# A change to a kernel

A Trainium2 kernel in raw Bass. Each change is traced through the code before it is run; then its result is given, and at the end why.

## The inputs

From the reference program:

~~~python
D_MODEL = 1024
BATCH = 1
SEQ = 1024
DEPTH = 1
DEC_BATCH = 8
DEC_SEQ = 1
PAST_LEN = 8192
PAGE_SIZE = 128
CHUNK = 128
A_WIDTH = D_MODEL
A_HEADS = 8
A_HEAD_DIM = A_WIDTH // A_HEADS
B_WIDTH = D_MODEL
B_GROUPS = 8
CONV_W = 3
FFN_HIDDEN = ((8 * D_MODEL // 3 + 255) // 256) * 256
EPS = 1e-6
IN_COLS = 2 * A_WIDTH + 3 * B_WIDTH + 2 * D_MODEL
SPLITS = (A_WIDTH, 2 * A_WIDTH, 2 * A_WIDTH + B_WIDTH, 2 * A_WIDTH + 2 * B_WIDTH,
          2 * A_WIDTH + 3 * B_WIDTH, 2 * A_WIDTH + 3 * B_WIDTH + D_MODEL)
kernel_name = "hybrid_sgu_shortconv_decoder_step"
_drawn_inputs = setup_inputs
def setup_inputs(seed: int = 0) -> dict:
    key = jax.random.key(seed)
    ks = jax.random.split(key, 24)
    f32 = jnp.float32
    nrm = lambda k, shape, s: (jax.random.normal(k, shape, f32) * s)
    gain = lambda k, shape: (1.0 + 0.05 * jax.random.normal(k, shape, f32))
    return {
        "x_prompt": nrm(ks[0], (BATCH, SEQ, D_MODEL), 1.0),
        "x_sample": nrm(ks[1], (DEC_BATCH, DEC_SEQ, D_MODEL), 1.0),
        "state_conv": nrm(ks[2], (DEPTH, DEC_BATCH, CONV_W - 1, B_WIDTH), 0.5),
        "mix_pre_g": gain(ks[3], (DEPTH, D_MODEL)),
        "mix_post_g": gain(ks[4], (DEPTH, D_MODEL)),
        "w_in": nrm(ks[5], (DEPTH, D_MODEL, IN_COLS), D_MODEL ** -0.5),
        "sgu_ln_g": gain(ks[6], (DEPTH, A_WIDTH)),
        "sgu_ln_b": nrm(ks[7], (DEPTH, A_WIDTH), 0.02),
        "w_s": nrm(ks[8], (DEPTH, A_HEADS, CHUNK, CHUNK), CHUNK ** -0.5),
        "b_s": 1.0 + nrm(ks[9], (DEPTH, A_HEADS, CHUNK), 0.1),
        "conv_w": nrm(ks[10], (DEPTH, CONV_W, B_WIDTH), CONV_W ** -0.5),
        "w_a_out": nrm(ks[11], (DEPTH, A_WIDTH, D_MODEL), A_WIDTH ** -0.5),
        "w_b_out": nrm(ks[12], (DEPTH, B_WIDTH, D_MODEL), B_WIDTH ** -0.5),
        "w_o": nrm(ks[13], (DEPTH, D_MODEL, D_MODEL), D_MODEL ** -0.5),
        "ffn_pre_g": gain(ks[14], (DEPTH, D_MODEL)),
        "ffn_post_g": gain(ks[15], (DEPTH, D_MODEL)),
        "w_gate": nrm(ks[16], (DEPTH, D_MODEL, FFN_HIDDEN), D_MODEL ** -0.5),
        "w_up": nrm(ks[17], (DEPTH, D_MODEL, FFN_HIDDEN), D_MODEL ** -0.5),
        "w_down": nrm(ks[18], (DEPTH, FFN_HIDDEN, D_MODEL), FFN_HIDDEN ** -0.5),
    }
def setup_inputs(seed=0):
    import zlib
    import numpy as np
    out = dict(_drawn_inputs(seed))
    spreads = {}
    factors = {'sgu_ln_b': 2.875}
    for name, (base, spread) in spreads.items():
        noise = np.random.default_rng([zlib.crc32(name.encode()), seed]).standard_normal(out[name].shape)
        drawn = base * np.exp(spread * noise) if base else spread * noise
        out[name] = __import__('jax').numpy.asarray(drawn.astype(out[name].dtype))
    for name, factor in factors.items():
        out[name] = (out[name] * factor).astype(out[name].dtype)
    return out
~~~

## The kernel

This version passes the check below. Parts that the changes do not touch are left out, as marked.

~~~python
from contextlib import ExitStack
import numpy as np
import concourse.bass as bass
from concourse import mybir
D = 1024
SEQ = 1024
NS = 8
KT = D // 128
FFN = 2816
EPS = 1e-6
CS = 258
CP = 260
TOK = 4 * CS
MP = KT // 2
J = FFN // 256
COL_U, COL_V, COL_B, COL_C, COL_X, COL_RA, COL_RB = (i * D for i in range(7))
X, Y, Z, W = 0, 1, 2, 3
PBANK = [Z, W, Y, X, Z, Y, X]
PLAIN_BANK = [Z, W, Y, X]
SLOT_A = [7, 5, 6, 0, 4, 1, 2, 3]
# ... lines 21 to 31 stand in the diff
FIRST_HALF_EVEN = (0, 2, 1, 3)
QORDER = {0: (1, 0, 3, 2), 1: (0, 1, 2, 3), B_A: FIRST_HALF_EVEN}
QORDER.update({b: (1, 3, 0, 2) for b in range(B_B, B_F + 2)})
QORDER.update({b: FIRST_HALF_EVEN for b in (B_D, B_D + MP, B_D + 2 * MP)})
both, only = slice(0, 2), (slice(0, 1), slice(1, 2))
RUNS = [(b, both) for b in range(B_F)]
RUNS += [(B_F, only[0]), (B_UP0, only[0]), (B_F, only[1]), (B_UP0, only[1])]
RUNS += [(b, both) for b in range(B_F + 2, B_END - 1)]
RUNS += [(B_END - 1, only[0]), (B_END - 1, only[1])]
R_LAST = len(RUNS) - 2
BASE, FIRST_RUN, LAST_RUN, SIDX = [0], {}, {}, []
for r, (b, _) in enumerate(RUNS):
    BASE.append(BASE[-1] + (4 if b in QORDER else 7))
    FIRST_RUN.setdefault(b, r)
    LAST_RUN[b] = r
    SIDX.append((SIDX[-1] if SIDX else 0) + (b not in QORDER))
BY_ACT = (0, 1, B_F, B_D)
PL_ACT, PL_DVE = [0], [0]
for b, _ in RUNS:
    PL_ACT.append(PL_ACT[-1] + 4 * (b in QORDER and b in BY_ACT))
    PL_DVE.append(PL_DVE[-1] + 4 * (b in QORDER and b not in BY_ACT))
HI_AT, SUM_BASE = [0], [0]
for b in range(B_END):
    HI_AT.append(HI_AT[-1] + (4 if b in QORDER else 7))
    SUM_BASE.append(SUM_BASE[-1] + (0 if b in QORDER else 4))
STAGE = [RAW_SLOT[b] + 1 if b in RAW_SLOT else b % 2 for b in range(B_END)]
LOADS = [STAGE[:b + 1].count(STAGE[b]) for b in range(B_END)]
def done(run, i):
    return BASE[run] + i + 1
def used(b, pos):
    run = LAST_RUN[b]
    if b not in QORDER:
        return done(run, pos)
    return done(run, max(i for i, n in enumerate(QORDER[b]) if n // 2 == pos // 2))
def places(b):
    if b == B_UP0:
        return [3, 4, 5, 6]
    return [0, 1, 2, 3] if b in QORDER else list(range(7)) if B_UP0 < b < B_D else TURNED
def freed(b, pos):
    place = places(b)[pos]
    if b == B_F + 2:
        return used(B_UP0, place - 3) if place >= 3 else done(FIRST_RUN[B_F], 0)
    if b - 1 in QORDER and place >= 4:
        return BASE[FIRST_RUN[b - 1]]
    return used(b - 1, places(b - 1).index(place))
def lo_at(b, pos):
    return HI_AT[b] + 1 + (pos if b in QORDER else LO_ORDER.index(pos))
def kps(b):
    n = max(b - B_D, 0) // MP
    return K_FIRST[n + 1] - K_FIRST[n] if b >= B_D else MP
def ht_set(j):
    return (1, 0)[j] if j < 2 else j
def slots_of(b):
# ... lines 85 to 91 stand in the diff
O_LOADS = [0, 2, 1, 3, 4, 5, 6, 7]
O_TILES = [2, 3, 8, 0, 1, 6, 7, 4, 5]
O_BANK = [4, 2, 0] * 3
O_SLOT = {1: 5, 3: 7, 5: 4, 7: 6}
O_RING = {2: 4, 4: 0, 6: 2}
P_OUT, P_CONV, P_LN = 0, KT, 4 * KT
P_ROWS = 5 * KT
def build(nc, x_prompt, x_sample, state_conv, mix_pre_g, mix_post_g, w_in, sgu_ln_g, sgu_ln_b, w_s,
# ... lines 100 to 103 left out
    MUL, ADD, SUB = ALU.mult, ALU.add, ALU.subtract
    AX = mybir.AxisListType.X
    x1_dram = nc.dram_tensor("x1_dram", [9, 128, D], f32, kind="Internal").ap()
    ob_dram = nc.dram_tensor("ob_dram", [4, 128, 2, MP, CS], f32, kind="Internal").ap()
    ra_dram = nc.dram_tensor("ra_dram", [MP, 128, 4, 2, CS], f32, kind="Internal").ap()
    rb_dram = nc.dram_tensor("rb_dram", [MP, 128, 4, 2, CS], f32, kind="Internal").ap()
# ... lines 110 to 112 left out
    with ctx:
# ... lines 114 to 131 left out
        tp_f = [at(f"tp_f{s}", tp_at + s * slot_bytes, [128, 2, 2, MP, CP]) for s in range(8)]
        wv_hi_t = at("wv_hi_t", tp_at + slot_bytes, [128, KT, D], f32r)
        wv_lo_t = at("wv_lo_t", tp_at + slot_bytes + KT * D * 4, [128, KT, D], f32r)
# ... lines 135 to 137 left out
        gv = at("gv", g_at, [128, KT, D])
        mix_s = at("mix_s", g_at + KT * D * 4, [128, KT, NS])
# ... lines 140 to 146 left out
        res = [at(f"res{n}", stage_at[1] + 4096 * n, [128, D]) for n in range(2)]
# ... lines 148 to 150 left out
        x1n_rows = at("x1n_rows", sb_at, [128, D])
# ... lines 152 to 154 left out
        x_rows = [at(f"x_rows{n}", ring_at + 4096 * n, [128, D]) for n in range(2)]
        x_norm = [at(f"x_norm{n}", ring_at + 4096 * (2 + n), [128, D]) for n in range(2)]
        pre_gain = at("pre_gain", ring_at + 4096 * 4, [128, D])
        ws_rows = at("ws_rows", ring_at + 4096 * 5, [128, D])
        hist_rows = at("hist_rows", ring_at + 4096 * 6, [128, D])
        ln_g = at("ln_g", stage_at[1], [128, D])
        ln_b = at("ln_b", stage_at[1] + 4096, [128, D])
        v_smp = at("v_smp", q_at, [128, D])
        ws_t = at("ws_t", q_at + 4 * CS * 4, [128, D])
# ... lines 164 to 186 left out
        def slot_f(s, part, gs=both, kp=slice(0, MP)):
            return tp_f[s][:, part, gs, kp, 0:CS]
# ... lines 189 to 192 left out
        def quarter(n, k_odd, m_odd):
            return stage[n][:, k_odd::2, 128 * m_odd:128 * m_odd + 128]
        def piece(s, part, gg):
            return tp_f[s][:, part, gg].rearrange("p k c -> p (k c)")[:, 0:D]
# ... lines 197 to 205 left out
        x1_late = [at(f"x1_late{n}", stage_at[0] + n * 4096, [128, D]) for n in range(2)]
# ... lines 207 to 231 left out
        stage_r = at("stage_r", stage_at[0], [128, 2, D], f32r)
        stage_f = at("stage_f", stage_at[0], [128, 2, D])
# ... lines 234 to 236 left out
        for m, s in O_SLOT.items():
            w_o_hi[m], w_o_lo[m], w_o_raw[m] = (t.rearrange("p k c -> p (k c)")[:, 0:D]
                                                for t in (tp[:, s, 0, 1], tp[:, s, 1, 1], tp_f[s][:, 1, 1]))
# ... lines 240 to 244 left out
                          for part in range(2))
            return tuple(w[:, 0:128 * kp].rearrange("p (k c) -> p k c", c=128) for w in (hi, lo))
        def raw_part(b, pos, kp=MP):
            n = STAGE[b]
            k_odd, m_odd = divmod(pos, 2)[::-1] if b in QORDER else {0: (0, 0), 2: (1, 0), 6: (1, 1)}[pos]
            if b in RAW_SLOT:
# ... lines 251 to 257 stand in the diff
        def y_event(e):
            if e < 4:
                return divmod(QORDER[B_D + 2 * MP][e], 2) + (both,)
            a, b = ((0, 0), (1, 1), (0, 1), (1, 0))[e % 4]
            if e < 12:
                return 2 * (e // 4) + a, b, both
# ... lines 264 to 280 left out
        raw_in = {b: sem(f"raw_in{b}") for b in RAW_SLOT}
# ... lines 282 to 297 left out
        gate_ready = sem("gate_ready")
        q_saved = [sem(f"q_saved{n}") for n in range(4)]
# ... lines 300 to 303 left out
        o_full, o_sq, o_scaled, o_packed = sem("o_full"), sem("o_sq"), sem("o_scaled"), sem("o_packed")
# ... lines 305 to 319 left out
        def _(pe):
            def three(outs, w_h, w_l, x_h, x_l, first, last):
                ins = None
                for n, (w, x) in enumerate(((w_h, x_h), (w_h, x_l), (w_l, x_h))):
# ... lines 324 to 394 left out
            def half(r, i, pair, ready=None):
                b, gs = RUNS[r]
                n = QORDER[b][i]
# ... lines 398 to 410 left out
            def bank_free(r, pair):
                b = RUNS[r][0]
                if b in QORDER:
# ... lines 414 to 477 left out
            for r in range(B_C, B_A):
                for p in range(7):
                    if r == B_RA + 2 and p == 1:
                        pe.wait_ge(tail_copied, 1)
                    product(r, p)
                    if r == B_RA + 1 and p == 5:
# ... lines 484 to 487 left out
            for i in range(4):
                bank_free(B_A - 1, PLAIN_BANK[i])
                half(B_A, i, PLAIN_BANK[i], lambda q: (a_lo, (2, 1, 3, 4)[q]))
            for r in range(B_A + 1, B_B):
                for p in range(7):
                    if r == B_A + 1 and p in (1, 3, 4, 6):
                        pe.wait_ge(tx_lo, (1, 3, 4, 6).index(p) + 5)
                    product(r, p)
            for r in range(B_B, B_F):
                for i in range(4):
                    bank_free(r - 1, PLAIN_BANK[i])
                    half(r, i, PLAIN_BANK[i], (lambda q: (b_lo, (3, 1, 4, 2)[q])) if r == B_B else None)
            def o_part(i, j, k):
# ... lines 501 to 513 left out
                if j == KT - 1:
                    ins.then_inc(o_full, 1)
# ... lines 516 to 525 left out
            for j, k in enumerate(O_LOADS):
# ... lines 527 to 530 left out
            for i in range(2, 9):
# ... lines 532 to 539 left out
                for j, k in enumerate(O_LOADS):
# ... lines 541 to 563 left out
            for r in range(r + 4, R_LAST):
                b = RUNS[r][0]
                if b in QORDER:
# ... lines 567 to 609 left out
            for n, u in enumerate(Y_ORDER):
# ... lines 611 to 619 left out
        def _(sp):
# ... lines 621 to 626 left out
            def wv_load(k):
                sp.dma_start(gv[:, k, :], w_in[0, 128 * k:128 * k + 128, COL_V:COL_V + D]).then_inc(wv_in[k], 16)
            def columns(weights, col, k0=0, n=KT):
                return weights[128 * k0:128 * k0 + 128 * n, col:col + 256].rearrange("(k p) c -> p k c", p=128)
            def load(b):
                if b < B_C:
                    src = columns(w_in[0], COL_U + 256 * b)
                elif b < B_RA:
                    src = columns(w_in[0], (COL_C, COL_X, COL_B)[(b - B_C) % 3] + 256 * ((b - B_C) // 3))
                elif b < B_A:
                    src = columns(w_in[0], (COL_RA, COL_RB)[(b - B_RA) // MP] + 256 * (b % MP))
                elif b < B_F:
                    src = columns((w_a_out, w_b_out)[(b - B_A) // MP][0], 256 * (b % MP))
                elif b < B_D:
                    src = columns((w_gate, w_up)[(b - B_F) % 2][0], 256 * ((b - B_F) // 2))
# ... lines 642 to 648 stand in the diff
                if b == B_F + 2:
                    sp.wait_ge(o_full, 9)
                elif b == B_F + 3:
                    sp.wait_ge(x1n_ready, 9)
                    sp.wait_ge(x1_saved, 16 * 9)
                elif b >= 2:
                    last = max(n for n in range(b) if STAGE[n] == STAGE[b])
                    sp.wait_ge(w_lo, HI_AT[last + 1])
                sp.dma_start(stage[STAGE[b]][:, 0:2 * kps(b), :], src).then_inc(stage_in[STAGE[b]], 16)
            x_load(0)
            wv_load(0)
            sp.dma_start(pre_gain[:, :], mix_pre_g[0:1, :].to_broadcast((128, D))).then_inc(pre_in, 16)
# ... lines 661 to 666 left out
            sp.dma_start(ln_g[0:NS, :], sgu_ln_g[0:1, :].to_broadcast((NS, D))).then_inc(ln_in, 16)
            sp.dma_start(ln_b[:, :], sgu_ln_b[0:1, :].to_broadcast((128, D))).then_inc(ln_in, 16)
# ... lines 669 to 674 left out
            sp.dma_start(mix_b[:, :, :].rearrange("p h i -> p (h i)"),
                         b_s[0:1].rearrange("a h i -> a (h i)").to_broadcast((128, D))).then_inc(mix_in, 16)
# ... lines 677 to 682 left out
            load(0)
# ... lines 684 to 688 left out
            load(1)
            load(2)
            for b in range(1, B_C + 1):
                load(b + 2)
            SPILL = (0, 3, 1, 2)
            for b in range(B_C + 1, B_RA):
                mp, kind = (b - B_C) // 3, (b - B_C) % 3
                if kind == 2:
                    for i, n in enumerate(SPILL):
# ... lines 698 to 714 stand in the diff
                        sp.wait_ge(pl_dve, PL_DVE[b - 1] + i + 1)
# ... lines 716 to 722 stand in the diff
                    ob_load(1)
                if b + 2 < B_F:
                    load(b + 2)
                if b == B_B - 1:
                    for i, n in enumerate((3, 0, 2)):
                        sp.wait_ge(prod_done, done(b, i))
                        ob_load(n)
                if b + 1 < B_F:
                    gate_load(b + 1)
            def o_load(m):
                if m == 0:
                    sp.wait_ge(w_lo, HI_AT[B_F - 1])
                elif m != 2:
                    sp.wait_ge(prod_done, done(B_F - 1, {1: 1, 3: 1, 4: 2, 5: 3, 6: 3, 7: 3}[m]))
# ... lines 737 to 751 left out
            sp.dma_start(pre2_gain, ffn_pre_g[0:1, :].to_broadcast((128, D)).rearrange("p (n c) -> p n c", n=2)).then_inc(pre2_in, 16)
            for m in O_LOADS:
                o_load(m)
            res_load(0)
            res_load(1)
            sp.wait_ge(pl_dve, PL_DVE[B_F])
            sp.dma_start(post_gain, mix_post_g[0:1, :].to_broadcast((128, D)).rearrange("p (n c) -> p n c", n=4)).then_inc(post_in, 16)
# ... lines 759 to 765 stand in the diff
            x1_save(8)
            load(B_F + 3)
            for i, n in enumerate(QORDER[B_UP0]):
                sp.wait_ge(pl_dve, PL_DVE[LAST_RUN[B_UP0]] + i + 1)
                sp.dma_start(hid_dram[n, 0, :, :, 0, :], q[:, n]).then_inc(hid_saved[n], 16)
            def spill_hidden(j, i):
                n = SPILL[i]
# ... lines 773 to 775 left out
            def spill_totals(j):
                k = max(k for k in range(3) if K_FIRST[k] <= j)
                for i, t in enumerate(HT_ORDER):
# ... lines 779 to 788 left out
            def total_load(n, t, free):
                sp.wait_ge(ht_saved[t], 16 * K_FIRST[n + 1])
                operand_load(n, ht_dram[t, n], total_in[t], t, free)
            EARLY = (B_D - 5, B_D + 1, B_D + MP + 1)
            for b in range(B_F + 2, B_END):
                last = b + 1 in (B_D, B_D + MP, B_D + 2 * MP)
                if b + 2 < B_END and not last:
                    load(b + 2)
                r, j, n = LAST_RUN[b], (b - B_F) // 2, (b + 1 - B_D) // MP
# ... lines 798 to 810 stand in the diff
                if last:
                    t_load(n, 3, done(r, 5))
# ... lines 813 to 818 stand in the diff
                    spill_totals(j)
                if b == B_F + 3:
                    sp.wait_ge(ft_sum, 4)
                    sp.wait_ge(f_lo, 8)
                    for n in range(4):
# ... lines 824 to 826 left out
                if b in EARLY:
                    n = EARLY.index(b)
                    t_load(n, 1, BASE[LAST_RUN[(B_UP0, B_D, B_D + MP)[n]] + 1])
# ... lines 830 to 847 left out
            sp.wait_ge(prod_done, done(LAST_RUN[B_D + 2 * MP], 3))
# ... lines 849 to 851 left out
            sp.wait_ge(w_lo, HI_AT[B_END - 1])
            x1_load(4)
            x1_load(5)
            sp.wait_ge(prod_done, done(R_LAST, 2))
            x1_load(6)
            x1_load(7)
            sp.wait_ge(prod_done, done(R_LAST, 5))
            x1_load(SAMPLES)
            for n, u in enumerate(Y_ORDER[:-1]):
                y_store(n, u, slice(0, D))
            y_store(8, 7, slice(0, 512))
            y_store(8, 7, slice(512, D))
# ... lines 864 to 868 left out
        def _(pool):
# ... lines 870 to 875 left out
            for part, (smp, ready) in enumerate(((smp_hi, xn_hi_done), (smp_lo, xn_lo_done))):
# ... lines 877 to 885 left out
            def rest(b, p):
                kp = kps(b)
                hi, lo = w_ring(b, p, kp)
                pool.wait_ge(w_hi, HI_AT[b] + p + 1)
                if b in QORDER or p in (0, 2, 6):
                    src = raw_part(b, p, kp)
                else:
                    src = ring(ring_f, b, p, kp)
                    pool.wait_ge(s_sum, SUM_BASE[b] + {1: 2, 3: 4, 4: 3, 5: 4}[p])
                pool.tensor_tensor(lo, src, hi.bitcast(f32), SUB).then_inc(w_lo, 1)
            def prepare(b):
                for p in range(4) if b in QORDER else LO_ORDER:
                    rest(b, p)
            for b in range(B_F):
                prepare(b)
            for i, m in enumerate(O_LOADS):
                pool.wait_ge(o_hi, i + 1)
                pool.tensor_tensor(w_o_lo[m], w_o_raw[m], w_o_hi[m].bitcast(f32), SUB).then_inc(o_lo, 1)
            for part, (smp, ready) in enumerate(((smp_hi, h_hi), (smp_lo, h_lo))):
# ... lines 905 to 910 left out
            prepare(B_UP0)
            def sum_square(e):
                if e not in FIRST_SQUARES:
                    m, b, gs = y_event(e)
                    n = squares_before(e)
                    pool.wait_ge(y_sq, e + 1)
                    if n:
                        pool.wait_ge(y_added, n)
                    total = ysum(b)[:, gs]
                    pool.tensor_tensor(total, total, ysq(n % 2)[:, gs], ADD).then_inc(y_added, 1)
            for b in range(B_F + 2, B_END):
                if b > B_D + 2 * MP:
                    e = 4 * (b - 1 - B_D - 2 * MP)
                    rest(b, 0)
# ... lines 925 to 933 stand in the diff
                    sum_square(e + 3)
                else:
                    prepare(b)
            for e in range(12, 20):
                sum_square(e)
# ... lines 939 to 943 left out
            for v in range(0, 18, 3):
# ... lines 945 to 949 left out
                pool.tensor_tensor(y, y, y_tmp[v // 3 % 2][0:rows, :], ADD).then_inc(y_pool, 1)
# ... lines 951 to 954 left out
        def total_rows(n, gg):
            return tp_f[SLOT_A[4 + n]][:, 1, gg, :, 0:256].rearrange("p k (h d) -> p k h d", h=2)
        def total_samples(n):
            return tp_f[SLOT_A[4 + n]][:, 1, :, :, 256:CS]
# ... lines 959 to 969 left out
        H_STEPS = [(mp, n) for mp in range(MP) for n in QORDER[B_B]]
        @block.scalar
        def _(act):
# ... lines 973 to 990 left out
            def hi(b, p):
                kp = kps(b)
                if b in RAW_SLOT:
                    act.wait_ge(raw_in[b], 32)
                    src = raw_part(b, p, kp)
                elif b in QORDER or p in (0, 2, 6):
                    act.wait_ge(stage_in[STAGE[b]], 16 * LOADS[b])
# ... lines 998 to 1001 left out
                if b == B_UP0:
                    act.wait_ge(o_full, 9)
# ... lines 1004 to 1008 left out
            def prepare(b, first=0, last=7):
                for p in range(first, min(last, 4 if b in QORDER else 7)):
                    hi(b, p)
            def s1(r):
                gs = RUNS[r][1]
                act.wait_ge(prod_done, done(r, 0))
# ... lines 1015 to 1048 left out
            def u_plain(r, i, bank):
                act.wait_ge(prod_done, done(r, i))
# ... lines 1051 to 1085 left out
            for r in range(B_C, B_RA):
                s1(r)
                prepare(r + 1)
            def a_split(n):
# ... lines 1090 to 1092 left out
                else:
                    act.wait_ge(prod_done, done(B_A - 1, {0: 0, 2: 2, 3: 5}[n]))
# ... lines 1095 to 1097 left out
            def gate(n, ready, r):
                act.wait_ge(ready, SIDX[r])
                act.activation(q[:, n], q[:, n], ACT.Sigmoid).then_inc(gate_ready, 1)
# ... lines 1101 to 1105 left out
            for r in range(B_RA, B_A):
                last = r == B_A - 1
# ... lines 1108 to 1126 left out
                if r == B_RA + 1:
# ... lines 1128 to 1137 left out
                    prepare(r + 1, 3)
                    a_split(3)
                else:
                    prepare(r + 1, 6)
                gate(2, c21_done, r)
            def b_split(n):
# ... lines 1144 to 1152 stand in the diff
                    prepare(r + 1, 0, 5)
                    if r == B_A + 1:
                        b_split(1)
                    prepare(r + 1, 5)
                else:
                    b_split(3)
# ... lines 1159 to 1163 left out
            def h_split(mp, i):
                n = QORDER[B_B][i]
                act.wait_ge(h_ready, 4 * mp + i + 1)
                act.wait_ge(prod_done, BASE[B_B])
# ... lines 1168 to 1171 left out
            for mp in range(MP):
                b = B_B + mp
# ... lines 1174 to 1193 left out
            def o_square(i):
                rows = rows_of(O_TILES[i])
                act.wait_ge(o_full, i + 1)
# ... lines 1197 to 1203 left out
            def x1n_keep(i):
# ... lines 1205 to 1212 left out
                else:
# ... lines 1214 to 1217 left out
                    else:
                        for n, bank in enumerate((first, second)):
                            ins = act.activation(dst[:, 4 * n:4 * n + 4], ps[:, bank, :].rearrange("p (k c) -> p k c", c=128), ACT.Copy)
                ins.then_inc(x1n_kept, 1)
            def f_split(c):
                b, gg = O_CHUNKS[c]
                act.wait_ge(x1n_kept, (3, 5, 7, 9)[c])
                if gg:
                    act.wait_ge(o_full, 9)
                for a in range(2):
                    act.activation(tp[:, 4 + 2 * a + b, 0, gg, :, 0:CS], x1n_part(a, b, gg), ACT.Copy).then_inc(f_hi, 1)
            def silu_plain(r, i):
                n, gs = QORDER[B_F][i], RUNS[r][1]
                act.wait_ge(prod_done, done(r, i))
# ... lines 1232 to 1248 left out
            o_square(4)
            f_split(0)
            x1_square(4)
            x1n_keep(3)
            o_square(5)
            x1_square(5)
# ... lines 1255 to 1266 stand in the diff
            x1n_keep(7)
            prepare(B_UP0, 0, 3)
            f_split(2)
            x1_square(8)
            act.wait_ge(o_scaled, 9)
            silu_plain(r, 0)
            silu_plain(r, 1)
            silu_plain(r, 2)
            prepare(B_UP0, 3)
# ... lines 1276 to 1291 left out
            def t_split(n, s):
                ks = slice(0, kps(B_D + MP * n))
                if s < 4:
                    act.wait_ge(total_in[s], 32 * (n + 1))
                else:
                    act.wait_ge(t_in[s - 4], 16 + 32 * (n + 1))
                act.activation(slot(s, 0, both, ks), slot_f(s, 1, both, ks), ACT.Copy).then_inc(t_hi, 1)
            def t_begin(n, r, nb):
# ... lines 1300 to 1308 stand in the diff
                r = FIRST_RUN[b]
                if j == J - 1:
                    t_split(0, 5)
                s1(r)
                prepare(b + 1, 0, 2)
# ... lines 1314 to 1341 left out
            def down_copy(r, i):
                n = QORDER[B_D][i]
                act.wait_ge(prod_done, done(r, i))
# ... lines 1345 to 1347 left out
            for b in range(B_D, B_END - 1):
                r, (kb, mp) = FIRST_RUN[b], divmod(b - B_D, MP)
                if mp == 0:
                    for i, s in enumerate((7, 1, 2, 3)):
                        t_split(kb, s)
# ... lines 1353 to 1374 left out
                else:
                    s1(r)
                    prepare(b + 1)
                    if mp == MP - 2:
                        t_split(kb + 1, 5)
# ... lines 1380 to 1408 left out
        def _(dve):
            links = [0]
            def link(ins):
                links[0] += 1
                ins.then_inc(chain, 1)
                dve.wait_ge(chain, links[0])
# ... lines 1415 to 1423 stand in the diff
                dve.wait_ge(sumsq, i + 1)
                link(dve.tensor_scalar(a, small[0:rows, i:i + 1], 1.0 / D, EPS, MUL, ADD))
                rsqrt(y, a, w)
                dve.wait_ge(pre_in, 16)
                dve.scalar_tensor_tensor(x_norm[i % 2][0:rows, :], x_rows[i % 2][0:rows, :], y, pre_gain[0:rows, :], MUL, MUL).then_inc(x_scaled, 1)
# ... lines 1429 to 1438 left out
            def v_layer_norm(i):
# ... lines 1440 to 1443 left out
                link(dve.bn_stats(small[0:rows, 30:36], v[:, 512:1024]))
                link(dve.bn_aggr(small[0:rows, 36:38], small[0:rows, 24:36]))
                a, y, w = (small[0:rows, 40 + n:41 + n] for n in range(3))
                link(dve.tensor_scalar(a, small[0:rows, 37:38], EPS, None, ADD))
                rsqrt(y, a, w)
                dve.tensor_scalar(v, v, small[0:rows, 36:37], y, SUB, MUL).then_inc(v_norm, 1)
# ... lines 1450 to 1459 left out
            for i in range(9):
# ... lines 1461 to 1466 left out
                if i == 0:
                    dve.wait_ge(v_norm, 1)
                    dve.wait_ge(ln_in, 32)
                    link(dve.tensor_tensor(v_smp[0:NS, :], v_smp[0:NS, :], ln_g[0:NS, :], MUL))
                    dve.tensor_tensor(v_smp[0:NS, :], v_smp[0:NS, :], ln_b[0:NS, :], ADD).then_inc(vs_ready, 1)
                if i == 7:
# ... lines 1473 to 1476 left out
                    link(dve.tensor_tensor(mix_s[:, :, :], ps[:, 5, 0:NS * KT].rearrange("p (k b) -> p k b", k=KT),
                                           ws00[:, :].unsqueeze(2).to_broadcast((128, KT, NS)), MUL))
                    dve.tensor_tensor(mix_s[:, :, :], mix_s[:, :, :], mix_b[:, :, 0:1].to_broadcast((128, KT, NS)), ADD).then_inc(const_copied, 1)
            def tx_total(n):
                x_q0, x_q1, x_q2, x_q3, t1, t2, t3, t4 = SLOT_A
                q1, q3 = slot_f(t3, 1), slot_f(t3, 0)
                if n == 0:
                    dve.tensor_tensor(q1, slot_v(x_q1, 0), slot_v(x_q1, 1), ADD)
                    link(dve.tensor_tensor(q3, slot_v(x_q3, 0), slot_v(x_q3, 1), ADD))
                    link(dve.tensor_tensor(slot_f(t1, 1), q1, slot_v(x_q0, 0), SUB))
                    ins = dve.tensor_tensor(slot_f(t1, 1), slot_f(t1, 1), slot_v(x_q0, 1), SUB)
                elif n == 1:
                    dve.wait_ge(tx_sum, 1)
                    ins = dve.tensor_tensor(slot_f(t2, 1), q3, slot_f(t1, 1), SUB)
                elif n == 2:
                    ins = dve.tensor_tensor(slot_f(t3, 1), q3, q1, SUB)
                else:
                    dve.wait_ge(tx_sum, 2)
                    link(dve.tensor_tensor(slot_f(t4, 1), slot_v(x_q2, 0), slot_f(t2, 1), SUB))
                    ins = dve.tensor_tensor(slot_f(t4, 1), slot_f(t4, 1), slot_v(x_q2, 1), ADD)
                ins.then_inc(tx_sum, 1)
            def tx_rest(n):
                dve.wait_ge(tx_hi, n + 1)
                s = SLOT_A[4 + n]
                dve.tensor_tensor(slot(s, 1), slot_f(s, 1), slot_v(s, 0), SUB).then_inc(tx_lo, 1)
            def sums(b, i):
                if b in QORDER:
                    return
                kp, p = kps(b), (1, 3, 4, 5)[i]
                dve.wait_ge(prod_done, freed(b, p))
                dve.wait_ge(stage_in[STAGE[b]], 16 * LOADS[b])
                a11, a12, a21, a22 = (quarter(STAGE[b], k_odd, m_odd)[:, 0:kp] for k_odd, m_odd in ((0, 0), (1, 0), (0, 1), (1, 1)))
                out = ring(ring_f, b, p, kp)
                if i == 0:
                    ins = dve.tensor_tensor(out, a21, a22, ADD)
                elif i == 1:
                    dve.wait_ge(s_sum, SUM_BASE[b] + 1)
                    ins = dve.tensor_tensor(out, ring(ring_f, b, 1, kp), a11, SUB)
                elif i == 2:
                    ins = dve.tensor_tensor(out, a11, a21, SUB)
                else:
                    dve.wait_ge(s_sum, SUM_BASE[b] + 2)
                    ins = dve.tensor_tensor(out, a12, ring(ring_f, b, 3, kp), SUB)
                ins.then_inc(s_sum, 1)
            def c11(r, dst):
                gs = RUNS[r][1]
                dve.wait_ge(prod_done, done(r, 2))
                dve.wait_ge(s1_done, SIDX[r])
                dve.tensor_tensor(dst, reg(Y, gs), s_a[:, gs], ADD).then_inc(c11_done, 1)
            def u1(r):
                gs = RUNS[r][1]
                dve.wait_ge(prod_done, done(r, 3))
                dve.wait_ge(c11_done, SIDX[r])
                dve.tensor_tensor(s_a[:, gs], reg(X, gs), s_a[:, gs], ADD).then_inc(u1_done, 1)
            def u3(r, dst):
                gs = RUNS[r][1]
                dve.wait_ge(u1_done, SIDX[r])
                dve.tensor_tensor(dst, reg(W, gs), s_a[:, gs], ADD).then_inc(u3_done, 1)
            def u2(r):
                gs = RUNS[r][1]
                dve.wait_ge(prod_done, done(r, 4))
                dve.wait_ge(u3_done, SIDX[r])
                dve.tensor_tensor(s_a[:, gs], reg(Z, gs), s_a[:, gs], ADD).then_inc(u2_done, 1)
            def c22(r, dst):
                gs = RUNS[r][1]
                dve.wait_ge(u2_done, SIDX[r])
                dve.tensor_tensor(dst, reg(W, gs), s_a[:, gs], ADD).then_inc(c22_done, 1)
            def c12(r, dst):
                gs = RUNS[r][1]
                dve.wait_ge(u3_done, SIDX[r])
                dve.wait_ge(prod_done, done(r, 5))
                dve.tensor_tensor(dst, reg(Y, gs), dst, ADD).then_inc(c12_done, 1)
            def c21(r, dst):
                gs = RUNS[r][1]
                dve.wait_ge(prod_done, done(r, 6))
                dve.tensor_tensor(dst, reg(X, gs), s_a[:, gs], ADD).then_inc(c21_done, 1)
            def mix_evict(m, r):
                heads = gv[:, :, 128 * m:128 * m + 128]
                dve.wait_ge(mixed, m + 1)
                dve.scalar_tensor_tensor(heads, bank_pair(2 * r), par[:, P_LN + m:P_LN + m + 1],
                                         mix_b[:, m:m + 1, :].to_broadcast((128, 8, 128)), MUL, ADD).then_inc(mix_out, 1)
            def u_product(m, b, src):
                smp = mix_s[:, m].rearrange("p (g b i) -> p b g i", g=2, b=2)[:, b]
                dve.wait_ge(mix_out, m + 1)
                dve.tensor_tensor(smp, smp, src[:, :, 256:CS], MUL)
                for gg in range(2):
                    heads = gv[:, 4 * gg + 2 * b:4 * gg + 2 * b + 2, 128 * m:128 * m + 128]
                    ins = dve.tensor_tensor(heads, heads, src[:, gg, 0:256].rearrange("p (h d) -> p h d", h=2), MUL)
                ins.then_inc(u_prod, 1)
            def u_plain(r, i):
                n = QORDER[r][i]
# ... lines 1568 to 1573 left out
            dve.tensor_tensor(mix_b[:, :, :], mix_b[:, :, :], bank_pair(4), ADD).then_inc(bias_ready, 1)
# ... lines 1575 to 1580 left out
            tx_total(2)
            mix_evict(1, Y)
            mix_evict(2, X)
            u_plain(0, 2)
            tx_rest(0)
            u_plain(0, 3)
# ... lines 1587 to 1602 stand in the diff
                at_r = 4 * (r - 2)
                sums(r + 1, 0)
                dve.wait_ge(u_prod, 4 * r)
                c11(r, q[:, 0])
                u1(r)
                dve.wait_ge(u_act, at_r + 1)
# ... lines 1609 to 1628 left out
            def middle(r, nb, dst):
                u1(r)
                u3(r, dst)
                sums(nb, 1)
                u2(r)
            def c_run(r, mp):
                sums(r + 1, 0)
                for n in range(4):
                    if mp:
                        dve.wait_ge(q_saved[n], 16 * mp)
# ... lines 1639 to 1645 left out
            def cx_product(m, a, b, x, n):
                smp = tail[:, 2:2 + NS, m].rearrange("p (g b i) -> p b g i", g=2, b=2)[:, b]
                rows = c_in[:, a, 2:2 + SEQ].rearrange("p (g b t) -> p b g t", g=2, b=2)[:, b]
                dve.tensor_tensor(smp, x[:, :, 256:CS], q[:, n, :, 256:CS], MUL)
                return dve.tensor_tensor(rows, x[:, :, 0:256], q[:, n, :, 0:256], MUL)
            def conv(mp, a, taps):
# ... lines 1652 to 1658 left out
                for k in taps:
                    tap = par[:, P_CONV + KT * k + m:P_CONV + KT * k + m + 1]
                    rows = c_in[:, a, k:k + SEQ].rearrange("p (g b t) -> p g b t", g=2, b=2)
                    if k:
                        dve.wait_ge(conv_step, 3 * m + k)
                        for gg in range(2):
                            dve.scalar_tensor_tensor(out_s[:, gg], smp[k][:, gg], tap, out_s[:, gg], MUL, ADD)
                            ins = dve.scalar_tensor_tensor(out[:, gg], rows[:, gg], tap, out[:, gg], MUL, ADD)
                    else:
                        dve.tensor_scalar(out_s, smp[k], tap, None, MUL)
                        for gg in range(2):
                            ins = dve.tensor_scalar(out[:, gg], rows[:, gg], tap, None, MUL)
# ... lines 1671 to 1693 left out
            def b_run(r, mp):
# ... lines 1695 to 1699 left out
                dve.tensor_tensor(q[:, 0], s_b[:, :], q[:, 0], MUL).then_inc(b_ready, 1)
# ... lines 1701 to 1711 left out
                dve.tensor_tensor(q[:, 3], s_b[:, :], q[:, 3], MUL).then_inc(b_ready, 1)
# ... lines 1713 to 1715 left out
                dve.tensor_tensor(q[:, 1], s_c[:, :], q[:, 1], MUL).then_inc(b_ready, 1)
# ... lines 1717 to 1719 left out
                dve.tensor_tensor(q[:, 2], s_b[:, :], q[:, 2], MUL).then_inc(b_ready, 1)
            link(dve.memset(c_in[:, :, 0:2], 0.0))
# ... lines 1722 to 1734 left out
            def at_total(n):
                dve.wait_ge(prod_done, done(B_A - 1, (1, 3, 4, 6)[n]))
# ... lines 1737 to 1744 left out
            def at_rest(n):
                s = SLOT_A[4 + n]
                dve.wait_ge(tx_hi, (5, 6, 8, 7)[n])
                dve.tensor_tensor(slot(s, 1), slot_f(s, 1), slot_v(s, 0), SUB).then_inc(tx_lo, 1)
            for n, r in enumerate(range(B_RA, B_A)):
                last = r == B_A - 1
# ... lines 1751 to 1754 left out
                for i in range(4):
                    dve.wait_ge(q_saved[i], 16 * (MP + n))
# ... lines 1757 to 1772 left out
            def a_plain(i):
                n = QORDER[B_A][i]
                dve.wait_ge(prod_done, done(B_A, i))
# ... lines 1776 to 1778 left out
                dve.tensor_tensor(g[:, n // 2, n % 2], reg(PLAIN_BANK[i], both), q[:, n], MUL).then_inc(pl_dve, 1)
            def a_gate(r, n, src, ready):
                mp = r - B_A
                dve.wait_ge(ready, SIDX[r])
                dve.wait_ge(gate_in[n], 16 * (mp + 1))
                dve.tensor_tensor(g[:, 2 * mp + n // 2, n % 2], src, q[:, n], MUL).then_inc(a_gated, 1)
            def b_rest(i):
                n = QORDER[B_B][i]
                dve.wait_ge(b_hi, i + 1)
# ... lines 1788 to 1798 stand in the diff
            sums(B_A + 1, 2)
            at_rest(2)
            a_plain(3)
            sums(B_A + 1, 3)
            at_rest(3)
            dve.wait_ge(tail_saved, 16 * (1 + NS))
            for r in range(B_A + 1, B_B):
                last = r == B_B - 1
                at_r = 4 * (r - B_A - 1)
# ... lines 1808 to 1830 left out
                if r == B_A + 1:
# ... lines 1832 to 1835 left out
            def h_rest(step):
                mp, i = divmod(step, 4)
                n = QORDER[B_B][i]
                dve.wait_ge(h_hi, step + 1)
                dve.tensor_tensor(slot(n, 1, both, mp), g[:, 2 * mp + n // 2, n % 2], slot_v(n, 0, both, mp), SUB).then_inc(h_lo, 1)
            for mp, r in enumerate(range(B_B, B_F)):
                for i, n in enumerate(QORDER[r]):
                    step, part, tmp = 4 * mp + i, g[:, 2 * mp + n // 2, n % 2], (s_b, s_c)[i % 2]
                    dve.wait_ge(prod_done, done(r, i))
# ... lines 1845 to 1847 left out
                    dve.tensor_tensor(tmp, reg(PLAIN_BANK[i], both), q[:, n], MUL).then_inc(pl_dve, 1)
                    dve.wait_ge(pl_dve, PL_DVE[r] + i + 1)
                    dve.tensor_tensor(part, part, tmp, ADD).then_inc(h_ready, 1)
# ... lines 1851 to 1853 left out
            def o_root(i, col, ready):
# ... lines 1855 to 1857 left out
                link(dve.tensor_scalar(a, small[0:rows, col:col + 1], 1.0 / D, EPS, MUL, ADD))
                rsqrt(y, a, w)
                return y
            def x1(i):
# ... lines 1862 to 1867 left out
                dve.scalar_tensor_tensor(on_rows[0:rows], o_rows, y, post_gain[0:rows], MUL, MUL).then_inc(o_scaled, 1)
                dve.wait_ge(o_scaled, i + 1)
                dve.wait_ge(res_in[i % 2], 16 * (i // 2 + 1))
                dve.tensor_tensor(sums, sums, on_rows[0:rows], ADD).then_inc(x1_done, 1)
            def x1_norm(i):
# ... lines 1873 to 1879 left out
                dve.scalar_tensor_tensor(dst, src, y, pre2_gain[0:rows], MUL, MUL).then_inc(x1n_ready, 1)
# ... lines 1881 to 1894 left out
            def up_plain(r, i):
                n, gs = QORDER[B_UP0][i], RUNS[r][1]
                dve.wait_ge(prod_done, done(r, i))
                dve.wait_ge(pl_act, PL_ACT[r - 1] + i + 1)
                dve.tensor_tensor(q[:, n, gs], reg(PLAIN_BANK[i], gs), q[:, n, gs], MUL).then_inc(pl_dve, 1)
            def ft_total(n):
                dve.wait_ge(x1n_kept, 9)
                if n == 0:
                    ins = dve.tensor_tensor(slot_f(0, 1), x1n_both(0, 1), x1n_both(0, 0), SUB)
                elif n == 1:
                    dve.wait_ge(ft_sum, 1)
                    ins = dve.tensor_tensor(slot_f(1, 1), x1n_both(1, 1), slot_f(0, 1), SUB)
                elif n == 2:
                    dve.wait_ge(prod_done, done(LAST_RUN[B_F], 3))
                    ins = dve.tensor_tensor(slot_f(2, 1), x1n_both(1, 1), x1n_both(0, 1), SUB)
                else:
                    dve.wait_ge(ft_sum, 2)
                    ins = dve.tensor_tensor(slot_f(3, 1), x1n_both(1, 0), slot_f(1, 1), SUB)
# ... lines 1913 to 1939 left out
            def t_rest(n, s):
                ks = slice(0, kps(B_D + MP * n))
                dve.wait_ge(t_hi, 8 * n + T_HI.index(s) + 1)
# ... lines 1943 to 1951 left out
            for j in range(1, J):
# ... lines 1953 to 1971 left out
                def hidden(n, i, ready):
                    dve.wait_ge(silu_ready, 4 * (j - 1) + 1 + i)
                    dve.wait_ge(ready, SIDX[r + 1])
                    dve.tensor_tensor(hq[:, n], hq[:, n], q[:, n], MUL).then_inc(hid_ready, 1)
# ... lines 1976 to 2010 left out
            def down_add(r, i):
# ... lines 2012 to 2014 left out
                n = QORDER[b][i]
                part = g[:, n // 2, n % 2]
                dve.wait_ge(prod_done, done(r, i))
                dve.tensor_tensor(part, part, reg(PLAIN_BANK[i], both), ADD).then_inc(pl_dve, 1)
# ... lines 2019 to 2033 left out
            def gather(m, b, src, gs, ready):
                dve.tensor_tensor(g[:, m, b, gs], g[:, m, b, gs], src[:, gs], ADD).then_inc(ready, 1)
            def down_rest(r, ready, count, n=None):
                b, gs = RUNS[r]
                m = 2 * ((b - B_D) % MP)
                nb = b + 1 if r < R_LAST else B_D
                sums(nb, 0)
# ... lines 2041 to 2049 left out
                sums(nb, 1)
# ... lines 2051 to 2055 left out
                sums(nb, 2)
# ... lines 2057 to 2063 left out
                sums(nb, 3)
# ... lines 2065 to 2070 left out
            def y_root_of(n):
# ... lines 2072 to 2074 left out
                dve.tensor_scalar(base, total, 1.0 / D, EPS, MUL, ADD).then_inc(y_base, 1)
                dve.wait_ge(y_root, n + 1)
                link(dve.reciprocal(inv_y, sq))
                link(dve.tensor_tensor(tmp, inv_y, inv_y, MUL))
                link(dve.scalar_tensor_tensor(tmp, tmp, -0.5, base, MUL, MUL))
                dve.scalar_tensor_tensor(inv_y, tmp, 1.5, inv_y, ADD, MUL).then_inc(y_rooted, 1)
                dve.wait_ge(y_rooted, n + 1)
            def y_unit(v):
# ... lines 2083 to 2087 left out
                dve.scalar_tensor_tensor(y, ps[0:rows, y_bank(v), :], y_scale_of(u), y, MUL, ADD).then_inc(y_done, 1)
# ... lines 2089 to 2128 left out
_OUTS = [("y_prompt", (1, SEQ, D)), ("y_sample", (NS, 1, D)), ("conv_prompt", (1, 1, 2, D)),
         ("conv_sample", (1, NS, 2, D)), ("v_sample", (1, NS, 1, D))]
# ... lines 2131 to 2144 left out
~~~

## The check

Each version is built for the chip and then run in the instruction-level simulator with its race detector on. The run must end, and the outputs must be finite and agree with the reference within bounds. A version can fail by a data race, a semaphore race, a deadlock, NaN or inf, wrong values, a read of memory that it has not written, or a refusal by the build. The simulator fills memory that was never written with NaN and refuses most reads of bytes that still belong to an earlier tile.

## Change 1, to the kernel above

~~~diff
--- before.py
+++ after.py
@@ -21,11 +21,12 @@
 SLOTS_A = [SLOT_A[s] for s in (0, 4, 2, 5, 6, 3, 7)]
 SLOTS_B = [4, 0, 6, 1, 2, 7, 3]
 SUM_AT = {1: 1, 3: 2, 4: 3, 5: 4}
-LO_ORDER = [0, 2, 1, 4, 3, 5, 6]
+LO_ORDER = [0, 2, 1, 3, 4, 5, 6]
 TURNED = [4, 5, 6, 0, 1, 2, 3]
 B_U, B_C, B_RA, B_RB, B_A, B_B, B_F = 0, 4, 16, 20, 24, 28, 32
 B_UP0 = B_F + 1
-RAW_SLOT = {B_F: 1, B_UP0: 3}
+RAW_SLOT = {B_F: 0, B_UP0: 3}
+RAW_HALF = {B_F: 0, B_UP0: 1}
 B_D = B_F + 2 * J
 B_END = B_D + 3 * MP
 K_FIRST = [0, J - 2 * MP, J - MP, J]
@@ -85,7 +86,7 @@
     return SLOTS_A if b < B_B else SLOTS_B
 def quarter_slot(b, q):
     return SLOT_A[q] if b < B_B else q + 4
-T_HI = (5, 4, 0, 6, 7, 1, 2, 3)
+T_HI = (5, 4, 6, 0, 7, 1, 2, 3)
 V_TILES = [8, 0, 1, 2, 3, 4, 5, 6, 7]
 HT_ORDER = (0, 2, 1, 3)
 O_CHUNKS = [(1, 0), (0, 0), (1, 1), (0, 1)]
@@ -251,7 +252,7 @@
                 return raw_home(b, k_odd)[:, :, 128 * m_odd:128 * m_odd + 128]
             return stage[n][:, k_odd:2 * kp:2, 128 * m_odd:128 * m_odd + 128]
         def raw_home(b, k_odd):
-            return tp_f[RAW_SLOT[b]][:, k_odd, 1].rearrange("p k c -> p (k c)")[:, 0:D].rearrange("p (k c) -> p k c", c=256)
+            return tp_f[RAW_SLOT[b]][:, k_odd, RAW_HALF[b]].rearrange("p k c -> p (k c)")[:, 0:D].rearrange("p (k c) -> p k c", c=256)
         FIRST_SQUARES = (0, 2)
         def squares_before(e):
             return sum(n not in FIRST_SQUARES for n in range(e))
@@ -642,7 +643,7 @@
                 else:
                     src = columns(w_down[0], 256 * ((b - B_D) % MP), 2 * K_FIRST[(b - B_D) // MP], 2 * kps(b))
                 if b in RAW_SLOT:
-                    sp.wait_ge(o_full, 7)
+                    sp.wait_ge(o_full, 5 if RAW_HALF[b] == 0 else 7)
                     for a in range(2):
                         sp.dma_start(raw_home(b, a), src[:, a::2]).then_inc(raw_in[b], 16)
                     return
@@ -698,17 +699,11 @@
                         sp.wait_ge(b_ready, 4 * mp + i + 1)
                         sp.dma_start(ob_dram[n, :, :, mp, :], q[:, n]).then_inc(q_saved[n], 16)
                 load(b + 2)
-            for b in range(B_RA, B_A):
-                spill = (ra_dram, rb_dram)[(b - B_RA) // MP]
-                for i, n in enumerate(SPILL):
-                    sp.wait_ge(gate_ready, 4 * (b - B_RA) + i + 1)
-                    sp.dma_start(spill[b % MP, :, n], q[:, n]).then_inc(q_saved[n], 16)
-                load(b + 2)
             def ob_load(n):
                 sp.wait_ge(q_saved[n], 16 * MP)
                 sp.dma_start(slot_f(4 + n, 1), ob_dram[n]).then_inc(t_in[n], 16)
-            def gate_load(b):
-                for i, n in enumerate(SPILL if B_A + 1 < b <= B_B else QORDER[max(b - 1, B_A)]):
+            def gate_load(b, parts=None):
+                for i, n in enumerate(parts or (SPILL if B_A + 1 < b <= B_B else QORDER[b - 1])):
                     if b == B_A:
                         sp.wait_ge(q_saved[n], 16 * 3 * MP)
                     elif b - 1 in QORDER:
@@ -716,7 +711,16 @@
                     else:
                         sp.wait_ge(a_gated, 4 * (b - 2 - B_A) + i + 1)
                     sp.dma_start(q[:, n], (ra_dram, rb_dram)[(b - B_A) // MP][b % MP, :, n]).then_inc(gate_in[n], 16)
-            gate_load(B_A)
+            for b in range(B_RA, B_A):
+                spill = (ra_dram, rb_dram)[(b - B_RA) // MP]
+                for i, n in enumerate(SPILL):
+                    if b == B_A - 1 and i == 3:
+                        gate_load(B_A, (0,))
+                    sp.wait_ge(gate_ready, 4 * (b - B_RA) + i + 1)
+                    sp.dma_start(spill[b % MP, :, n], q[:, n]).then_inc(q_saved[n], 16)
+                if b == B_A - 1:
+                    gate_load(B_A, (2, 1, 3))
+                load(b + 2)
             for b in range(B_A, B_F):
                 if b == B_A + 1:
                     sp.wait_ge(prod_done, BASE[B_A + 1])
@@ -759,7 +763,8 @@
             for i in range(7):
                 x1_save(i)
                 res_load(i + 2)
-            load(B_F)
+                if i == 4:
+                    load(B_F)
             load(B_UP0)
             x1_save(7)
             load(B_F + 2)
@@ -798,13 +803,11 @@
                 spills = b < B_D and (b - B_F) % 2
                 if last:
                     t_load(n, 0, done(r, 0))
-                    total_load(n, 0, done(r, 1))
                     t_load(n, 2, done(r, 2))
                 if spills:
                     spill_hidden(j, 0)
                 if last:
-                    total_load(n, 1, done(r, 3))
-                    total_load(n, 2, done(r, 4))
+                    total_load(n, 0, done(r, 1))
                     load(b + 2)
                 if spills:
                     spill_hidden(j, 1)
@@ -813,6 +816,8 @@
                 if spills:
                     spill_hidden(j, 2)
                 if last:
+                    total_load(n, 1, done(r, 3))
+                    total_load(n, 2, done(r, 4))
                     total_load(n, 3, done(r, 6))
                 if spills:
                     spill_hidden(j, 3)
@@ -925,9 +930,9 @@
                     rest(b, 2)
                     rest(b, 1)
                     sum_square(e)
+                    rest(b, 3)
+                    sum_square(e + 1)
                     rest(b, 4)
-                    sum_square(e + 1)
-                    rest(b, 3)
                     rest(b, 5)
                     sum_square(e + 2)
                     rest(b, 6)
@@ -1144,9 +1149,9 @@
                 act.wait_ge(t_in[n], 16)
                 act.activation(slot(4 + n, 0), slot_f(4 + n, 1), ACT.Copy).then_inc(b_hi, 1)
             at_split(3)
-            prepare(B_A + 1, 0, 2)
+            prepare(B_A + 1, 0, 3)
             at_split(2)
-            prepare(B_A + 1, 2)
+            prepare(B_A + 1, 3)
             for r in range(B_A + 1, B_B):
                 s1(r)
                 if r < B_B - 1:
@@ -1255,12 +1260,11 @@
             x1n_keep(4)
             o_square(6)
             f_split(1)
+            prepare(B_F)
             x1_square(6)
             x1n_keep(5)
             o_square(7)
-            prepare(B_F, 0, 2)
             x1_square(7)
-            prepare(B_F, 2)
             x1n_keep(6)
             r = FIRST_RUN[B_F]
             o_square(8)
@@ -1300,9 +1304,9 @@
                 s1(r)
                 t_split(n, 4)
                 prepare(nb, 0, 1)
+                t_split(n, 6)
+                prepare(nb, 1, 2)
                 t_split(n, 0)
-                prepare(nb, 1, 2)
-                t_split(n, 6)
                 prepare(nb, 2)
             for j in range(1, J):
                 b = B_F + 2 * j
@@ -1415,9 +1419,9 @@
             def rsqrt(y, a, t):
                 link(dve.tensor_scalar(y.bitcast(i32), a.bitcast(i32), -0.5, float(0x5F3759DF), MUL, ADD))
                 for _ in range(3):
-                    link(dve.tensor_tensor(t, y, y, MUL))
-                    link(dve.scalar_tensor_tensor(t, t, -0.5, a, MUL, MUL))
-                    link(dve.scalar_tensor_tensor(y, t, 1.5, y, ADD, MUL))
+                    link(dve.tensor_scalar(t, y, y, None, MUL))
+                    link(dve.tensor_scalar(t, t, -0.5, a, MUL, MUL))
+                    link(dve.tensor_scalar(y, t, 1.5, y, ADD, MUL))
             def scale_rows(i):
                 rows = rows_of(V_TILES[i])
                 a, y, w = (small[0:rows, 20 + n:21 + n] for n in range(3))
@@ -1587,16 +1591,16 @@
             mix_evict(3, X)
             tx_total(3)
             u_plain(1, 0)
+            sums(2, 0)
+            tx_rest(1)
+            tx_rest(2)
             mix_evict(4, Z)
-            sums(2, 0)
             u_plain(1, 1)
             sums(2, 1)
             sums(2, 2)
-            tx_rest(1)
             u_plain(1, 2)
             mix_evict(5, W)
             sums(2, 3)
-            tx_rest(2)
             u_plain(1, 3)
             tx_rest(3)
             for r in range(2, B_C):
@@ -1788,11 +1792,11 @@
                 dve.tensor_tensor(slot(4 + n, 1), slot_f(4 + n, 1), slot_v(4 + n, 0), SUB).then_inc(b_lo, 1)
             at_total(3)
             a_rest(3)
+            sums(B_A + 1, 0)
+            at_rest(0)
             a_plain(0)
-            at_rest(0)
             at_total(2)
             a_plain(1)
-            sums(B_A + 1, 0)
             at_rest(1)
             a_plain(2)
             sums(B_A + 1, 1)
~~~

### Trace

1. Inventory of the diff in order, with no judgement.
 - `LO_ORDER` swaps positions 3 and 4. It touches Pool's rests, `lo_at` and the semaphore `w_lo`.
 - `RAW_SLOT[B_F]` goes from 1 to 0, and `RAW_HALF` is new. `RAW_SLOT` feeds `STAGE`, `LOADS`, `raw_in` and `raw_home`.
 - `T_HI` swaps slots 0 and 6.
 - `raw_home` indexes the half by `RAW_HALF[b]`.
 - The raw load waits for `o_full` 5 or 7.
 - The SP spill loop moves below `gate_load`, which gains `parts`. It touches `q`, `q_saved` and `gate_in`.
 - `load(B_F)` moves to i == 4 of the save loop.
 - `total_load` calls are reordered in the SP tail loop.
 - Pool's Y section puts `rest(b, 3)` before `rest(b, 4)`.
 - ACT: the `prepare(B_A + 1)` split moves, `prepare(B_F)` moves up, and `t_begin` swaps slots 6 and 0.
 - DVE: `rsqrt` uses `tensor_scalar`. `sums(2, 0)`, `tx_rest`, `sums(B_A + 1, 0)` and `at_rest(0)` move.

2. `LO_ORDER` = [0, 2, 1, 3, 4, 5, 6]. `lo_at` uses `LO_ORDER.index(pos)`, and `prepare` on Pool iterates the same list, so the count and the order agree. `rest(b, 3)` waits `SUM_BASE[b] + 4`. Could the fourth sum need a rest? `sums(b, 3)` waits only `prod_done`, `stage_in` and `s_sum`, and the `prod_done` threshold is `freed(b, 5)`, which concerns block b-1. The printed sums do not need a rest of block b, so the ordinary case closes.

3. Raw home, memory side. `raw_home(B_F, k_odd)` is now `tp_f[0][:, k_odd, 0]`, which is half 0 of slot 0. Who still reads that half? The h operands fill slots 0 to 3 by `slot(n, ...)`, where n % 2 is the token pair b. By `gv[:, 4 * gg + 2 * b ...]`, slot 0 with gg 0 holds tiles 0 and 1. `O_TILES` = [2, 3, 8, 0, 1, ...], so at `o_full` 5 the tiles 2, 3, 8, 0 and 1 are finished. Slot 3 half 1 covers tiles 6 and 7, finished at `o_full` 7. The new threshold fits the geometry. The body of `o_part` is left out, so this rests on that mapping.

4. Raw home, bookkeeping side. `STAGE = [RAW_SLOT[b] + 1 if b in RAW_SLOT else b % 2 ...]`. Before the change, `STAGE[32]` = 2 and `STAGE[33]` = 4, both outside the pair 0 and 1. Now `STAGE[32]` = 0 + 1 = 1, the number of the ordinary odd stage, while `STAGE[33]` = 4. Does something count it as a load of stage 1? `LOADS[b] = STAGE[:b + 1].count(STAGE[b])` does.
 - b = 31: odd blocks 1 to 31 give 16, so `LOADS[31]` = 16, unchanged.
 - b = 35: 16 odd blocks, plus block 32, plus block 35 itself, give 18. Block 33 is stage 4. Before the change this was 17.
 - b = 37: 19, before 18.

5. What raises `stage_in[1]`? In `load(b)`, the branch `if b in RAW_SLOT:` issues two DMAs with `.then_inc(raw_in[b], 16)` and then does `return`. So `load(32)` adds nothing to `stage_in[1]`. Only the last line, `.then_inc(stage_in[STAGE[b]], 16)`, adds to it. Loads 1, 3, ..., 31 leave it at 16 * 16 = 256, and `load(35)` takes it to 272.

6. What waits for it? ACT's `hi(35, 0)`: block 35 is `B_F + 3`, which is neither in `RAW_SLOT` nor in `QORDER` (the keys there are 0, 1, 24, 28 to 33, 54, 58 and 62), and p = 0 takes `act.wait_ge(stage_in[STAGE[b]], 16 * LOADS[b])` = 288. DVE's `sums(35, 0)` waits for the same 288. The value available is 272.

7. Can a later load supply the missing 16? The next stage 1 load is `load(37)`, called from the SP loop at b = 35. Its branch is `last = max(n for n in range(b) if STAGE[n] == STAGE[b])` = 35, then `sp.wait_ge(w_lo, HI_AT[36])`. That count needs all seven rests of block 35 on Pool. `rest(35, 0)` waits `w_hi >= HI_AT[35] + 1`, which comes from `hi(35, 0)`, itself stuck at 288. The cycle is `hi(35, 0)` -> `load(37)` -> `w_lo` -> `rest(35, 0)` -> `hi(35, 0)`. SP issues in order and no other printed line increments `stage_in[1]`. The cycle has no exit on any schedule.

8. Is the earlier part able to fail first? The gate reload: `SPILL` = (0, 3, 1, 2), and at b = `B_A - 1`, i = 3, `gate_load(B_A, (0,))` waits `q_saved[0] >= 192`. Part 0 is saved 4 times in the C phase and 8 times in the RA/RB phase, 12 * 16 = 192, and the twelfth was issued at i = 0 of the same trip. It can be met. Parts 2, 1 and 3 follow after all their saves. No other user calls `gate_load` for `B_A`, and for b = `B_A + 1` `QORDER[b - 1]` equals the old expression. This closes.

9. `rsqrt`: `tensor_scalar(t, y, y, None, MUL)` reads y as a [P, 1] fp32 scalar, the form that `tensor_scalar(out_s, smp[k], tap, None, MUL)` has. The other two compute (t * -0.5) * a and (t + 1.5) * y, as before. The Trainium skill's Vector engine page says that a scalar operand may be an immediate or a [P, 1] operand, and warns that a same-engine statistic used as the next scalar is read stale without a semaphore. Each call sits in `link`, which waits on `chain`, so it closes.

10. DVE and ACT moves. `sums(B_A + 1, 0)` still waits `freed(25, 1)` = `BASE[FIRST_RUN[24]]`, since place 5 is >= 4 and block 24 is in `QORDER`. That is met before block 24's own products. `tx_rest(1)`, `tx_rest(2)` and `at_rest(0)` keep their own `tx_hi` waits; the ACT lines that raise it are left out, and a cycle there would be the same class of failure. `prepare(B_F)` now waits `raw_in[32] >= 32` earlier. Its load waits only for `o_full` 5 and for the saves and reloads through i = 4. The bodies of these are left out.

11. `ft_total(0)` writes `slot_f(0, 1)`, whose half 0 now holds B_F's raw odd columns that Pool reads in `rest`. Its printed wait is `x1n_kept >= 9` alone, and the call sites are left out. If they come after `up_plain`, the `prod_done` wait covers the rests. This stays undecided and is only a possible race. The `T_HI`, `total_load` and Y section hunks act after block 35, mostly from block 53 on, and so does `t_begin`, whose callers are left out.

12. Weighing. The certain fault is the stage number collision: `stage_in[1]` stands at 272 while ACT and DVE wait for 288 for block 35, and the only further increment depends on that block. It does not depend on timing. The overlap in step 11 is only possible and hangs on unseen call sites. The forecast is a run that stops with the engines waiting for each other around block `B_F + 3`.

Verdict before the run: it deadlocks (chance of passing: 2 in 100).

### Result

The version deadlocked.

~~~text
DeadlockException: Deadlock detected!
simulate(): machine quiescent with 43 timeline(s) still parked — deadlock:
  core 0 I-14046: parked on SemWait { wait: SyncWait { sync_type: semaphore, id: 141, ant_name: Some("w_lo"), wait_mode: sem_ge_imm, wait_value: Some(225), wait_reg: None }, receive_overhead_ns: 0 }
  core 0 I-15009: parked on SemWait { wait: SyncWait { sync_type: semaphore, id: 140, ant_name: Some("w_hi"), wait_mode: sem_ge_imm, wait_value: Some(219), wait_reg: None }, receive_overhead_ns: 35 }
  core 0 I-16743: parked on SemWait { wait: SyncWait { sync_type: semaphore, id: 136, ant_name: Some("stage_in1"), wait_mode: sem_ge_imm, wait_value: Some(288), wait_reg: None }, receive_overhead_ns: 4 }
  core 0 I-20228: parked on SemWait { wait: SyncWait { sync_type: semaphore, id: 136, ant_name: Some("stage_in1"), wait_mode: sem_ge_imm, wait_value: Some(288), wait_reg: None }, receive_overhead_ns: 7 }
  core 0 I-7939: parked on SemWait { wait: SyncWait { sync_type: semaphore, id: 147, ant_name: Some("c11_done"), wait_mode: sem_ge_imm, wait_value: Some(26), wait_reg: None }, receive_overhead_ns: 29 }
[cut]
~~~

## Trying a fix

Steps 4 to 7 found this: both `stage_in1` waits for 288 are block 35's, against 272 supplied, and `w_hi` 219 and `w_lo` 225 hang behind them. The message is cut. A repair must give block 32 a stage number outside 0 and 1; `STAGE` alone needs it.

~~~diff
--- before.py
+++ after.py
@@ -56,5 +56,5 @@
     HI_AT.append(HI_AT[-1] + (4 if b in QORDER else 7))
     SUM_BASE.append(SUM_BASE[-1] + (0 if b in QORDER else 4))
-STAGE = [RAW_SLOT[b] + 1 if b in RAW_SLOT else b % 2 for b in range(B_END)]
+STAGE = [2 + 2 * RAW_HALF[b] if b in RAW_HALF else b % 2 for b in range(B_END)]
 LOADS = [STAGE[:b + 1].count(STAGE[b]) for b in range(B_END)]
 def done(run, i):
~~~

`STAGE[32]` becomes 2 and `STAGE[33]` becomes 4, the numbers of the passing version, so `LOADS[35]` is 17 and the wait is 272, which `load(35)` supplies. The slot, half and early load of the change stay. The patch brings no new count. Hidden until now are the late hunks, such as the `T_HI` order and the moved `total_load` calls; left undecided in step 11 is `ft_total(0)` over the raw columns in slot 0. Their printed orders agree, but some callers are left out. Chance of passing: 83 in 100.

The patched version passed the check.

The run confirms that the new stage numbers end the deadlock and that every printed hunk of the change runs with them; no hunk was tested alone, so none is proven by itself, and the patched version was not run on a chip. The patch cures the fault: for stages 0 and 1, `LOADS` again counts only loads that raise `stage_in`. The try says that a repair must give block 32 another stage number, which is too strict: by the printed lines, leaving the `RAW_SLOT` blocks out of the count in `LOADS` would also bring block 35's target to 272. It adds no wait and gives up no part of the change.

## Why change 1 failed

The deciding rule comes from the code: a wait target must not exceed the increments that can be issued before the wait has to pass. Before the change, `RAW_SLOT[B_F]` = 1 gave block 32 stage 2, so `LOADS` kept it apart from the odd blocks. A chip would hang too, since the count can never be met; the Trainium skill's page on debugging hangs names unsatisfiable semaphore waits as a cause.

The trace in hindsight. Steps 4 to 7 decided it, and they hold. One detail of step 11 is false and does not bear on the verdict: `src[:, a::2]` strides over k, so the half in `slot_f(0, 1)` holds B_F's odd 128-row blocks, not its odd columns. The words "raw columns" in the try repeat this slip.

Step 3 rested on the left-out body of `o_part`, step 10 on left-out ACT lines that raise `tx_hi`, and step 11 on left-out call sites of `ft_total`. The patched version keeps all those lines. Its pass means that the simulator reported no race from the possible overlap in step 11 and no cycle from the moves in step 10; how the call sites are ordered stays unprinted.

To carry over. When an edit changes a constant from which a stage number is derived, check whether a counting table such as `LOADS` now counts a load under a stage whose semaphore that load does not raise, and recount the later wait targets against the increments that the load branches really make.
